# A change to a kernel

A Trainium2 kernel in Tile for eight cores. Each change is traced through the code before it is run; then its result is given, and at the end why.

## The inputs

From the reference program:

~~~python
D_MODEL = 1024
BATCH = 1
SEQ = 512
DEPTH = 2
D_FF = 4 * D_MODEL
EPS = 1e-6
NEG_BIG = -1e30
M_HEADS = 4
M_DIM = D_MODEL // 16
M_WIDTH = M_HEADS * M_DIM
M_CONV = 4
M_CHUNK = 128
A_HEADS = 4
A_DIM = D_MODEL // 16
A_WIDTH = A_HEADS * 2 * A_DIM
ROT_DIM = A_DIM // 4
ROPE_THETA = 500000.0
Q_BLOCK = 128
H_HEADS = 4
H_DK = D_MODEL // 16
H_DV = D_MODEL // 16
H_WIDTH = H_HEADS * H_DV
H_CHUNK = 64
D_MIX = M_WIDTH + A_WIDTH + H_WIDTH
M_COLS = 4 * M_WIDTH + 2 * M_HEADS
A_COLS = 3 * A_WIDTH
H_COLS = 4 * H_WIDTH
D_IN = M_COLS + A_COLS + H_COLS
kernel_name = 'hymba_style_mlstm_diffattn_hgrn2'
_drawn_inputs = setup_float32
def setup_float32(seed: int = 0) -> dict:
    key = jax.random.key(0)
    ks = jax.random.split(key, 20)
    f32 = jnp.float32
    nrm = lambda k, shp, s: jax.random.normal(k, shp, f32) * s
    f_bias = jnp.broadcast_to(jnp.linspace(3.0, 6.0, M_HEADS, dtype=f32), (DEPTH, M_HEADS))
    mlstm_gate_b = jnp.stack([nrm(ks[4], (DEPTH, M_HEADS), 0.1), f_bias + nrm(ks[5], (DEPTH, M_HEADS), 0.1)], axis=1)
    return {
        'x': jax.random.normal(ks[0], (BATCH, SEQ, D_MODEL), f32),
        'norm1_g': 1.0 + nrm(ks[1], (DEPTH, D_MODEL), 0.02),
        'w_in': nrm(ks[2], (DEPTH, D_MODEL, D_IN), D_MODEL ** -0.5),
        'mlstm_conv_w': nrm(ks[3], (DEPTH, M_CONV, 2 * M_WIDTH), M_CONV ** -0.5),
        'mlstm_gate_b': mlstm_gate_b,
        'mlstm_norm_g': 1.0 + nrm(ks[6], (DEPTH, M_DIM), 0.02),
        'diff_q_norm_g': 1.0 + nrm(ks[7], (DEPTH, A_DIM), 0.02),
        'diff_k_norm_g': 1.0 + nrm(ks[8], (DEPTH, A_DIM), 0.02),
        'diff_lambda': nrm(ks[9], (DEPTH, 4, A_DIM), 0.1),
        'diff_subln_g': 1.0 + nrm(ks[10], (DEPTH, 2 * A_DIM), 0.02),
        'hgrn_lb_param': nrm(ks[11], (DEPTH, H_HEADS * H_DK), 1.0),
        'hgrn_norm_g': 1.0 + nrm(ks[12], (DEPTH, H_DV), 0.02),
        'w_out': nrm(ks[13], (DEPTH, D_MIX, D_MODEL), D_MIX ** -0.5),
        'norm2_g': 1.0 + nrm(ks[14], (DEPTH, D_MODEL), 0.02),
        'w_up': nrm(ks[15], (DEPTH, D_MODEL, D_FF), D_MODEL ** -0.5),
        'w_down': nrm(ks[16], (DEPTH, D_FF, D_MODEL), D_FF ** -0.5),
    }
def setup_float32(seed=0):
    import zlib
    import numpy as np
    out = dict(_drawn_inputs(seed))
    spreads = {}
    factors = {'mlstm_norm_g': 8.0,
     'diff_q_norm_g': 4.968,
     'diff_k_norm_g': 4.705,
     'diff_subln_g': 4.471,
     'hgrn_lb_param': 3.101,
     'hgrn_norm_g': 8.0}
    for name, (base, spread) in spreads.items():
        noise = np.random.default_rng([zlib.crc32(name.encode()), seed]).standard_normal(out[name].shape)
        drawn = base * np.exp(spread * noise) if base else spread * noise
        out[name] = __import__('jax').numpy.asarray(drawn.astype(out[name].dtype))
    for name, factor in factors.items():
        out[name] = (out[name] * factor).astype(out[name].dtype)
    return out
def setup_inputs():
    return {k: jnp.asarray(v).astype(jnp.bfloat16) for k, v in setup_float32(0).items()}
~~~

## The kernel

This version passes the check below. Parts that the changes do not touch are left out, as marked.

~~~python
import math
import ml_dtypes
import numpy as np
import concourse.bass as bass
import concourse.tile as tile
from concourse import mybir
AF = mybir.ActivationFunctionType
ALU = mybir.AluOpType
AX = mybir.AxisListType
BF = mybir.dt.bfloat16
F32 = mybir.dt.float32
G8 = [list(range(8))]
T = 512
EPS = 1e-6
# ... lines 15 to 23 left out
def _consts():
# ... lines 25 to 33 left out
    perm = np.zeros((128, 128), np.float32)
# ... lines 35 to 42 left out
    bo = np.zeros((128, 128), np.float32)
    bo[:64, :64] = 1.0 / 64
    bo[64:, 64:] = 1.0 / 64
    neg = np.where(i[None, :] > i[:, None], -1e30, 0.0).astype(np.float32)
# ... lines 47 to 63 left out
    c["B"] = np.concatenate(
# ... lines 65 to 67 left out
        axis=1,
# ... lines 69 to 71 left out
def kernel(tc, ins, outs):
# ... lines 73 to 82 left out
    with tc.tile_pool(name="sb", bufs=1) as sb, tc.tile_pool(name="wk", bufs=2) as wk, tc.tile_pool(
        name="ps", bufs=8, space=bass.MemoryType.PSUM
    ) as ps, tc.manual_schedule(engines={mybir.EngineType.PE, mybir.EngineType.SP}):
        nc.scalar.preload_act_table_set("natural_log_exp_and_others")
        def pt(name):
            return ps.tile([128, 512], F32, name=name, tag="b")
        def ptb(name):
            return ps.tile([128, 1024], BF, name=name, tag="b")
        V, S, PE, POOL = nc.vector, nc.scalar, nc.tensor, nc.gpsimd
        def warm(n, p):
            for _ in range(n):
                PE.matmul(p[:], cid[:], filler[:], start=True, stop=True)
# ... lines 95 to 97 left out
        cid = sb.tile([128, 128], BF, name="cid")
# ... lines 99 to 108 left out
        win = [sb.tile([128, 8, 514], BF, name=f"win{l}") for l in range(2)]
# ... lines 110 to 117 left out
        cA_d = nc.inline_tensor(C["A"], name="c_A")
# ... lines 119 to 190 left out
        onesf = sb.tile([128, 128], F32, name="onesf")
# ... lines 192 to 205 left out
        identf = sb.tile([128, 128], F32, name="identf")
        V.tensor_copy(identf[:], cid[:])
        sst = sb.tile([128, 4], F32, name="sst0")
# ... lines 209 to 216 left out
        def xtok(xa, k, b):
            return bf(xa[b // 2])[:, k, 128 * (b % 2) : 128 * (b % 2) + 128]
        def bf(t):
            return t[:].bitcast(BF)
        xall = x_tiles("0")
        xres = sb.tile([128, 512], F32, name="xres0")
        def first_res():
            p = ptb("xot")
            for b in range(4):
                PE.transpose(p[:, b * 128 : (b + 1) * 128], xo[:, b, :], cid[:])
            PE.transpose(p[:, 512:516], spo[:], cid[0:4, 0:4])
            V.tensor_copy(xres[:], p[:, 0:512])
            V.tensor_copy(gcol[:, 8:12], p[:, 512:516])
        def first_x(xlo=None):
            first_stats((0, 1))
            for k in range(8):
# ... lines 233 to 236 left out
                for h in range(2):
                    ph = p[:, 256 * h : 256 * h + 256]
                    xh = bf(xall[h])[:, k, 0:256]
                    if xlo is not None or k % 4 == 3:
                        S.activation(xh, ph, AF.Copy, scale=g)
                    else:
                        V.tensor_scalar(xh, ph, g, None, op0=ALU.mult)
                    if xlo is not None:
                        V.scalar_tensor_tensor(xlo[h][:, k, :], ph, g, xh, op0=ALU.mult, op1=ALU.subtract)
                if xlo is None and k == 3:
                    first_stats((2,))
            first_stats((2, 3) if xlo is not None else (3,))
        pc = sb.tile([128, 16], F32, name="pc")
        rb = sb.tile([128, 768], F32, name="rb")
        nlam = sb.tile([128, 2], F32, name="nlam")
        dg = sb.tile([128, 2, 4, 128], BF, name="dg")
        def small_cols():
            p = ptb("spt")
            PE.transpose(p[:, 0:16], sp[:], cid[0:16, 0:16])
            V.tensor_copy(pc[:], p[:, 0:16])
        def small_rows(n):
            for a in range(0, n, 512):
                m = min(512, n - a)
                p = pt("rbp")
                PE.matmul(p[:, 0:m], ones[0:1, :], rowp[:, a : a + m], start=True, stop=True)
                S.copy(rb[:, a : a + m], p[:, 0:m])
        def params_a():
            small_cols()
            V.tensor_scalar(pc[:, 0:2], pc[:, 0:2], 0.125, None, op0=ALU.mult)
            small_rows(768)
            lp = sb.tile([128, 4, 64], F32, name="lp")
            rl = rb[:, 0:512].rearrange("p (a two d) -> p a two d", two=2, d=64)
            POOL.tensor_tensor(lp[:], rl[:, :, 0, :], rl[:, :, 1, :], op=ALU.mult)
            ls = sb.tile([128, 4], F32, name="ls")
            V.tensor_reduce(ls[:], lp[:], axis=AX.X, op=ALU.add)
            S.activation(ls[:], ls[:], AF.Exp)
            for l in range(2):
                V.tensor_tensor(nlam[:, l : l + 1], ls[:, 2 * l + 1 : 2 * l + 2], ls[:, 2 * l : 2 * l + 1], op=ALU.subtract)
                li = 0.8 - 0.6 * math.exp(-0.3 * l)
                V.tensor_scalar(nlam[:, l : l + 1], nlam[:, l : l + 1], -li, None, op0=ALU.add)
                POOL.tensor_scalar(
                    rb[:, 512 + 128 * l : 640 + 128 * l], rb[:, 512 + 128 * l : 640 + 128 * l], 1.0 - li, None, op0=ALU.mult
                )
        def lower_bound(p0, p1, shape, nm):
            mx = sb.tile(shape, F32, name=nm + "mx")
            e = [sb.tile(shape, F32, name=f"{nm}e{i}") for i in range(2)]
            V.tensor_tensor(mx[:], p0, p1, op=ALU.max)
            V.tensor_tensor(e[0][:], p0, mx[:], op=ALU.subtract)
            V.tensor_tensor(e[1][:], p1, mx[:], op=ALU.subtract)
            for i in range(2):
                S.activation(e[i][:], e[i][:], AF.Exp)
            V.tensor_tensor(mx[:], e[0][:], e[1][:], op=ALU.add)
            V.reciprocal(mx[:], mx[:])
            lb = sb.tile(shape, F32, name=nm + "lb")
            V.tensor_tensor(lb[:], e[1][:], mx[:], op=ALU.mult)
            return lb, e[0], mx
        def rstd_act(out, in_, scale, eps=True):
            if eps:
                S.activation(out, in_, AF.Ln, scale=scale, bias=epst[0 : in_.shape[0], :])
            else:
                S.activation(out, in_, AF.Ln, scale=scale)
            S.activation(out, out, AF.Exp, scale=-0.5)
        def rstd_into(r, ss, power, hs=slice(0, 4)):
            S.activation(r[:, hs], ss[:, hs], AF.Ln, scale=1.0 / 1024, bias=epst[:])
            S.activation(r[:, hs], r[:, hs], AF.Exp, scale=power)
        def token_rstd(ss, nm, power):
            r = sb.tile([128, 4], F32, name="tr" + nm, tag="tr")
            rstd_into(r, ss, power)
            return r
        def diag4(cols, nm):
            d = sb.tile([128, 4, 128], F32, name="d4" + nm, tag="d4")
            V.tensor_tensor(
                d[:], identf[:].unsqueeze(1).to_broadcast([128, 4, 128]),
                cols[:].unsqueeze(2).to_broadcast([128, 4, 128]), op=ALU.mult,
            )
            return d[:].rearrange("p b t -> p (b t)")
        def rank_sum(xh, ss, h):
            n = xh.shape[2] - 128
            V.tensor_reduce(
                ss[:, 2 * h + 2 - n : 2 * h + 2], xh[:, :, 128:].rearrange("p r b -> p b r"), axis=AX.X, op=ALU.add
            )
        def project(p, w, c0, xa, h, extra=None):
            hs = slice(256 * h, 256 * h + 256)
            for k in range(8):
                PE.matmul(p[:, hs], w[:, k, c0 : c0 + 128], bf(xa[h])[:, k, 0:256], start=k == 0, stop=extra is None and k == 7)
                if extra is not None:
                    PE.matmul(p[:, hs], w[:, k, c0 : c0 + 128], extra[h][:, k, :], start=False, stop=k == 7)
        def project_tok(w, xa, b):
            p = pt("ptok")
            for k in range(8):
                PE.matmul(p[:, 0:322], xtok(xa, k, b), w[:, k, 192:514], start=k == 0, stop=k == 7)
            return p
        def row_cast(p, cols, b0, n):
            r = wk.tile([128, 8], BF, name="rhl", tag="rhl")
            V.tensor_copy(r[:, 0:n], cols[:, b0 : b0 + n])
            V.tensor_tensor(r[:, 4 : 4 + n], cols[:, b0 : b0 + n], r[:, 0:n], op=ALU.subtract)
            for i in range(2):
                d = wk.tile([128, n, 128], BF, name="rd", tag=f"rd{i}")
                V.tensor_tensor(
                    d[:], cid[:].unsqueeze(1).to_broadcast([128, n, 128]),
                    r[:, 4 * i : 4 * i + n].unsqueeze(2).to_broadcast([128, n, 128]), op=ALU.mult,
                )
                PE.matmul(p, ones[:], d[:].rearrange("p b t -> p (b t)"), start=i == 0, stop=i == 1)
        def row_tile(nm):
            return sb.tile([128, 512], F32, name="rs" + nm, tag="rs")
        def row_rstd(rc, rs, h):
            p = pt("prs")
            row_cast(p[:, 0:256], rc, 2 * h, 2)
            S.copy(rs[:, 256 * h : 256 * h + 256], p[:, 0:256])
        def out_t(tok, mixT, h):
            p = ptb("mt")
            for j in range(2):
                PE.transpose(p[:, j * 128 : (j + 1) * 128], tok[:, 2 * h + j, :], cid[:])
            V.tensor_copy(mixT[:, 256 * h : 256 * h + 256], p[:, 0:256])
        def mixer_a(l, xa, sst, tok, mixT, sfx, pre=None):
            w = win[l]
            xlo = None
            if l == 0:
                xlo = [sb.tile([128, 8, 256], BF, name=f"xlo{h}", tag=f"gath{h}") for h in range(2)]
# ... lines 356 to 462 stand in the diff
                else:
                    V.tensor_copy(at[:, 0:n], ap_[:, 0:n])
                o = pt("po")
                for j in range(i + 1):
                    PE.matmul(o[:, 0:128], at[:, j * 128 : (j + 1) * 128], v[:, j, :], start=j == 0, stop=j == i)
                osq = wk.tile([128, 128], F32, name="osq", tag="f4")
                ss = wk.tile([128, 1], F32, name="ss", tag="ss")
                S.activation(osq[:], o[:, 0:128], AF.Square, accum_out=ss[:])
                rstd_act(ss[:], ss[:], 1.0 / 128)
# ... lines 472 to 485 stand in the diff
            cmask2 = cB[:, 1536:1920].rearrange("p (a t) -> p a t", a=12)
            negm = cB[:, 2048:2176]
            def st(shape, dt, nm, **kw):
                return sb.tile(shape, dt, name=nm + sfx, tag="B" + nm, **kw)
            G = st([128, 4, 130], F32, "G")
            L3 = st([128, 4, 64], F32, "L3")
            vh = st([128, 4, 2, 65], BF, "vh")
            gi = st([128, 4, 2], F32, "gi")
            AT = st([128, 2, 2, 128], BF, "AT")
            nrc = st([128, 4], F32, "nrc")
            ub = st([128, 516], BF, "ub")
            POOL.memset(vh[:, :, :, 64:65], 1.0)
            POOL.memset(ub[:, 0:3], 0.0)
            def tok_post(b, p):
                rcb = rc[:, b : b + 1]
                V.tensor_scalar(nrc[:, b : b + 1], rcb, -1.0, None, op0=ALU.mult)
                S.activation(L3[:, b, :], p[:, 0:64], AF.Exp, scale=nrc[:, b : b + 1])
                S.activation(G[:, b, :], p[:, 64:194], AF.Copy, scale=rcb)
            def tok_rest(b, p):
                S.activation(
                    vh[:, b, :, 0:64], p[:, 194:322].rearrange("p (a d) -> p a d", a=2), AF.Copy, scale=rc[:, b : b + 1]
                )
            lh = st([128, 2, 2, 64], BF, "lh")
            ll = st([128, 2, 2, 64], BF, "ll")
            l2 = st([128, 4, 64], F32, "l2")
            ld = st([128, 4, 64], F32, "ld")
            def forget(b0, b1):
                bs, n = slice(b0, b1), b1 - b0
                e = L3[:, bs, :]
                bh = lambda t: t[:].rearrange("p j h d -> p h j d")[:, b0 // 2 : b1 // 2]
                hj = lambda t: t.rearrange("p (h j) d -> p h j d", j=2)
                V.tensor_scalar(e, e, 1e17, None, op0=ALU.min)
                if l == 0:
                    S.activation(ld[:, bs, :], e, AF.Ln, bias=1.0)
                    V.tensor_scalar(bh(lh), hj(ld[:, bs, :]), -1.0, None, op0=ALU.mult)
                    for h in range(b0 // 2, b1 // 2):
# ... lines 522 to 524 left out
                else:
                    V.tensor_tensor(l2[:, bs, :], e, lbr[0][:].unsqueeze(1).to_broadcast([128, n, 64]), op=ALU.mult)
                    S.activation(e, e, AF.Ln, bias=1.0)
                    S.activation(l2[:, bs, :], l2[:, bs, :], AF.Ln, bias=1.0)
                    V.tensor_tensor(bh(lh), hj(l2[:, bs, :]), hj(e), op=ALU.subtract)
                    POOL.tensor_tensor(ld[:, bs, :], l2[:, bs, :], e, op=ALU.subtract)
                    V.tensor_tensor(bh(ll), hj(ld[:, bs, :]), bh(lh), op=ALU.subtract)
# ... lines 532 to 540 left out
            def gates(b0, b1):
                bs, n = slice(b0, b1), b1 - b0
                V.tensor_tensor(gi[:, bs, :], G[:, bs, 128:130], gb.unsqueeze(1).to_broadcast([128, n, 2]), op=ALU.add)
                fx = gi[:, bs, 1]
                V.scalar_tensor_tensor(ax[:, bs], fx, -1.0, fx, op0=ALU.mult, op1=ALU.max)
                S.activation(ax[:, bs], ax[:, bs], AF.Exp, scale=-1.0)
                S.activation(ax[:, bs], ax[:, bs], AF.Ln, bias=1.0)
                V.scalar_tensor_tensor(lfm[:, bs], fx, 0.0, ax[:, bs], op0=ALU.min, op1=ALU.subtract)
                c0 = max(b0, 1)
                V.tensor_tensor_scan(
                    lfc[:, c0:b1], lfm[:, c0 - 1 : b1 - 1], zr[:, c0:b1], lfc[:, c0 - 1 : c0], op0=ALU.add, op1=ALU.add
                )
            def gate_sum(b0, b1):
                bs = slice(b0, b1)
                pF = pt("pF")
                PE.matmul(pF[:, bs], trif[:], lfm[:, bs], start=True, stop=False)
                PE.matmul(pF[:, bs], onesf[:], lfc[:, bs], start=False, stop=True)
                V.tensor_copy(Fc[:, bs], pF[:, bs])
                V.tensor_tensor(gc[:, bs], gi[:, bs, 0], Fc[:, bs], op=ALU.subtract)
                V.tensor_scalar(gk[:, bs], gc[:, bs], -math.log(32.0), None, op0=ALU.add)
            def gate_max(b0, b1):
                pr = pt("pr")
                for b in range(b0, b1):
                    PE.transpose(pr[0:1, 128 * b : 128 * b + 128], gc[:, b : b + 1], identf[:])
                ts = slice(128 * b0, 128 * b1)
                V.tensor_tensor_scan(
                    mrow[:, ts], pr[0:1, ts], nrow[:, ts], 0.0 if b0 == 0 else mrow[:, 128 * b0 - 1 : 128 * b0], op0=ALU.max, op1=ALU.max
                )
            xqf = wk.tile([128, 2, 256], F32, name="xqf", tag="f2", bufs=2)
            def hgrn_in(h):
                ts = slice(256 * h, 256 * h + 256)
                for a in range(2):
                    ps_ = slice(64 * a, 64 * a + 64)
                    V.tensor_tensor(xqf[64 * h : 64 * h + 64, a, :], pqf[ps_, ts], rs[ps_, ts], op=ALU.mult)
            def conv_in(h):
                V.tensor_tensor(
                    ub[:, 3 + 256 * h : 259 + 256 * h], pm[:, 256 * h : 256 * h + 256], rs[:, 256 * h : 256 * h + 256], op=ALU.mult
                )
            def conv(h):
                for j in range(4):
                    PE.matmul(
                        pcv[:, 256 * h : 256 * h + 256], dg[:, l, j, :], ub[:, j + 256 * h : j + 256 * h + 256], start=j == 0, stop=j == 3
# ... lines 583 to 585 left out
            def out_gates():
                th = st([128, 4, 128], F32, "th")
                S.activation(th[:], G[:, :, 0:128], AF.Tanh, scale=0.5)
                V.scalar_tensor_tensor(
                    sgo[:], th[:, :, 0:64], 1.0, rb[:, 64 * l : 64 * l + 64].unsqueeze(1).to_broadcast([128, 4, 64]), op0=ALU.add, op1=ALU.mult
                )
                V.scalar_tensor_tensor(sgg[:], th[:, :, 64:128], 1.0, xg[:], op0=ALU.add, op1=ALU.mult)
            if l == 0:
                first_x()
                pm, pqf = pt("pmqk"), pt("pqf")
                for h in range(2):
                    project(pm, w, 0, xa, h)
                rc = sb.tile([128, 4], F32, name="rc0b", tag="rc")
                rstd_into(rc, sst, -0.5)
                rs = row_tile("0")
                for h in range(2):
                    row_rstd(rc, rs, h)
                    conv_in(h)
                small_cols()
                small_rows(388)
                POOL.tensor_scalar(rb[:, 0:256], rb[:, 0:256], 0.5, None, op0=ALU.mult)
                for i in range(2):
                    for j in range(4):
                        POOL.tensor_scalar(dg[:, i, j, :], cid[:], pc[:, 4 * i + j : 4 * i + j + 1], None, op0=ALU.mult)
                for b in range(4):
                    p_ = project_tok(w, xa, b)
                    tok_post(b, p_)
                    if b < 3:
                        tok_rest(b, p_)
                forget(0, 4)
                gates(0, 4)
                tok_rest(3, p_)
                S.preload_act_table_set("exp_and_others")
                pcv = pt("pcv")
                for h in range(2):
                    conv(h)
                project(pqf, w, 128, xa, 0)
                gate_sum(0, 4)
# ... lines 624 to 630 stand in the diff
                tok_rest(0, ptoks[0])
                tok_post(1, ptoks[1])
                rank_sum(xa[1], sst, 1)
                rstd_into(rc, sst, -0.5, slice(2, 4))
                tok_rest(1, ptoks[1])
                forget(0, 2)
                gates(0, 2)
                pcv = pt("pcv")
                conv(0)
                p2 = project_tok(w, xa, 2)
                row_rstd(rc, rs, 1)
                tok_post(2, p2)
                tok_rest(2, p2)
                p3 = project_tok(w, xa, 3)
                tok_post(3, p3)
                gate_sum(0, 2)
                project(pm, w, 0, xa, 1)
                gate_max(0, 2)
                forget(2, 4)
                gates(2, 4)
                tok_rest(3, p3)
                S.preload_act_table_set("exp_and_others")
                conv_in(1)
                project(pqf, w, 128, xa, 1)
# ... lines 655 to 657 left out
            POOL.tensor_tensor(
                xg[:], G[:, :, 64:128], rb[:, 128 + 64 * l : 192 + 64 * l].unsqueeze(1).to_broadcast([128, 4, 64]), op=ALU.mult
            )
            POOL.memset(AT[:], 0.0)
            tc_ = wk.tile([128, 512], F32, name="tc", tag="f1", bufs=2)
            S.activation(tc_[:], pcv[:], AF.Tanh, scale=0.5)
# ... lines 664 to 668 left out
            tq = wk.tile([128, 2, 256], F32, name="tq", tag="f2", bufs=2)
            S.activation(tq[:], xqf[:], AF.Tanh, scale=0.5)
            q2 = st([128, 256], BF, "q2")
            k2 = st([128, 256], BF, "k2")
            V.scalar_tensor_tensor(kb[:], tc_[64:128, :], 1.0, pcv[64:128, :], op0=ALU.add, op1=ALU.mult)
            V.scalar_tensor_tensor(qk[:], tc_[0:64, :], 1.0, pcv[0:64, :], op0=ALU.add, op1=ALU.mult)
            V.scalar_tensor_tensor(q2[:], tq[:, 0, :], 1.0, xqf[:, 0, :], op0=ALU.add, op1=ALU.mult)
            if l == 0:
                V.tensor_scalar(k2[:], tq[:, 1, :], -0.25, 0.25, op0=ALU.mult, op1=ALU.add)
            else:
                V.tensor_scalar(k2[:], tq[:, 1, :], omc[1], omc[0], op0=ALU.mult, op1=ALU.add)
            E = st([128, 2, 8, 128], BF, "E")
            EC = st([128, 256], BF, "EC")
            def decay(j):
                ea, eb = pt("ea"), pt("eb")
# ... lines 684 to 689 left out
                S.activation(E[:, j, 0:4, :], ea[:].rearrange("p (a t) -> p a t", a=4), AF.Exp)
                S.activation(E[:, j, 4:8, :], eb[:].rearrange("p (a t) -> p a t", a=4), AF.Exp)
            W = []
            def weight(j):
                w_ = sb.tile([128, (4 - j) * 128], F32, name=f"W{j}" + sfx, tag=("rs2", "act", "BW2", "BW3")[j])
                S.activation(w_[:], spot[j], AF.Exp, scale=-1.0, bias=gk[:, j : j + 1])
                W.append(w_)
            Ps = []
            def scores(j):
                n = (4 - j) * 128
                s = pt("pS")
                PE.matmul(s[:, 0:n], kb[:, 128 * j : 128 * j + 128], qk[:, 128 * j :], start=True, stop=True)
                P = st([128, 512], BF, f"P{j}")
                V.tensor_tensor(P[:, 0:n], s[:, 0:n], W[j][:], op=ALU.mult)
                Ps.append(P)
            decay(0)
            ec = pt("ec")
# ... lines 707 to 712 left out
            ):
                hs = slice(64 * h, 64 * h + 64)
# ... lines 715 to 719 left out
            S.activation(EC[:], ec[:, 0:256], AF.Exp)
# ... lines 721 to 723 left out
            pM = [pt(f"pM{i}") for i in range(3)]
            spot = [pM[0][:, 0:512], pM[1][:, 0:384], pM[2][:, 0:256], pM[1][:, 384:512]]
            for j in range(4):
                PE.matmul(spot[j], ones[0:1, :], mrow[:, 128 * j :], start=True, stop=False)
                PE.matmul(spot[j][:, 0:128], cid[:], negm, start=False, stop=True)
            pmc = pt("pmc")
# ... lines 730 to 732 left out
            V.tensor_tensor(enm[:], pmc[:, 0:4], Fc[:], op=ALU.add)
            V.tensor_scalar(enm[:], enm[:], -40.0, None, op0=ALU.max)
            for j in range(4):
                weight(j)
                scores(j)
            S.activation(enm[:], enm[:], AF.Exp, scale=-1.0)
            S.preload_act_table_set("natural_log_exp_and_others")
            X = st([128, 2, 8, 128], BF, "X")
            qv = q2[:].rearrange("p (j t) -> p j t", j=2)
            kv = k2[:].rearrange("p (j t) -> p j t", j=2)
            for li, m in enumerate(LEVELS):
                eng = POOL if m in (16, 2) else V
                for side, src in ((0, kv), (1, qv)):
                    sl = lambda a: a.rearrange("p j (b s m) -> p j b s m", s=2, m=m)[:, :, :, side, :]
                    eng.tensor_tensor(sl(X[:, :, li, :]), sl(E[:, :, li, :]), sl(src), op=ALU.mult)
# ... lines 748 to 753 left out
            def intra(h):
# ... lines 755 to 758 left out
                for j in range(2):
# ... lines 760 to 765 left out
                    for li in range(6):
                        for b in range(0, 128, 32):
                            bs = slice(b, b + 32)
# ... lines 769 to 780 left out
                for a in range(4):
                    bs = slice(32 * a, 32 * a + 32)
# ... lines 783 to 798 left out
            def output(h):
# ... lines 800 to 806 left out
                bs = slice(2 * h, 2 * h + 2)
# ... lines 808 to 837 left out
            for h in range(2):
                bs = slice(2 * h, 2 * h + 2)
# ... lines 840 to 844 left out
        def gather(cc, sem, dst, src):
            return cc.remote_dma_broadcast_einops(dst[:], src, remote_sem=sem, repeat="R p f -> S p R f")
# ... lines 847 to 851 left out
        def send_x(cc, sem, xr, gain, dst, nm, h):
# ... lines 853 to 857 left out
            return gather(cc, sem, dst, xb[:])
        lbr, omc = [], []
        pre = None
        for l in range(2):
            mixT = sb.tile([128, 512], BF, name=f"mixT{l}", tag="mixT")
            xg2 = sb.tile([128, 512], F32, name=f"xg2{l}", tag="part")
            tok = sb.tile([128, 4, 128], BF, name=f"tok{l}", tag="tok")
# ... lines 865 to 868 left out
            def arm_b():
# ... lines 870 to 873 left out
                if l == 0:
                    load_win_b(1)
                    lbr.append(lower_bound(rb[:, 256:320], rb[:, 320:384], [128, 64], "lbr")[0])
                    _, e_, r_ = lower_bound(pc[:, 8:9], pc[:, 9:10], [128, 1], "lbc")
# ... lines 878 to 887 left out
            HS = [slice(0, 256), slice(256, 512)]
            xres2 = sb.tile([128, 512], F32, name=f"xres2{l}", tag="xres2")
            POOL.tensor_scalar(xg2[:], xres[:], gcol[:, 8 + l : 9 + l], None, op0=ALU.mult)
# ... lines 891 to 895 left out
            def up(h, between=lambda m: None):
                if h == 1:
                    rank_sum(x2[1], ss2, 1)
                for m in range(4):
                    between(m)
                    p = pt("pup")
# ... lines 902 to 905 left out
                    r = wk.tile([128, 256], BF, name="r", tag="r")
                    S.activation(r[:], p[:, 0:256], AF.Relu)
                    V.tensor_tensor(act[:, m, HS[h]], r[:], r[:], op=ALU.mult)
            with tc.collective(replica_groups=G8, shared_outs=[t[:] for t in mixall + x2], sems=4) as cc:
                s_ = cc.sems
                def w_out(h, inc):
                    cc.wait_inc(s_[h], inc, acquire=[mixall[h][:]])
                    p = pt("pwo")
# ... lines 914 to 916 left out
                    V.scalar_tensor_tensor(
                        bf(xb)[:, 0:256], p[:, 0:256], gcol[:, 8 + l : 9 + l], xg2[:, HS[h]], op0=ALU.mult, op1=ALU.add
                    )
                    V.tensor_tensor(xres2[:, HS[h]], p[:, 0:256], xres[:, HS[h]], op=ALU.add)
                    return xb
                xb0 = w_out(0, gather(cc, s_[0], mixall[0], mixT[:, HS[0]]))
                incx = [gather(cc, s_[2], x2[0], xb0[:])]
                out_t(tok, mixT, 1)
                inc1 = gather(cc, s_[1], mixall[1], mixT[:, HS[1]])
                warm(7, pt("idle"))
                cc.wait_inc(s_[2], incx[0], acquire=[x2[0][:]])
                state = []
                def second_half(m):
                    if m == 1:
                        state.append(w_out(1, inc1))
                    elif m == 2:
                        xb = state[0]
                        p = pt("pss")
# ... lines 935 to 937 left out
                        incx.append(gather(cc, s_[3], x2[1], xb[:]))
                up(0, second_half)
                cc.wait_inc(s_[3], incx[1], acquire=[x2[1][:]])
            dump(f"x1{l}", xres2[:])
            def down(h, between=None):
                for m in range(8):
                    if between is not None and m == 5:
                        between()
                    p = pt("pdn")
# ... lines 947 to 952 left out
                    else:
                        S.copy(part[:, h, m, :], p[:, 0:256])
            def reduce(h, out):
                p = pt("psum")
                for k in range(8):
                    PE.matmul(p[:, 0:256], cid[:], prt[h][:, k, :], start=k == 0, stop=k == 7)
                y = wk.tile([128, 256], F32, name="y", tag="y")
                V.tensor_tensor(y[:], p[:, 0:256], rs2[:, HS[h]], op=ALU.mult)
                V.tensor_tensor(out, y[:], xres2[:, HS[h]], op=ALU.add)
            prt = [sb.tile([128, 8, 256], BF, name=f"prt{l}{h}", tag=f"gath{h}") for h in range(2)]
            if l == 0:
                xres = sb.tile([128, 512], F32, name=f"xresn{l}", tag="xresn")
                xall = x_tiles(f"n{l}")
                sst = sb.tile([128, 4], F32, name="sst1")
                dsts = xall
            else:
# ... lines 969 to 971 left out
                dsts = fin
            with tc.collective(replica_groups=G8, shared_outs=[t[:] for t in prt] + [t[:] if l == 0 else t for t in dsts], sems=4) as cc:
                s_ = cc.sems
                def exchange(h):
                    return cc.remote_dma_broadcast_einops(prt[h][:], part[:, h, :, :], remote_sem=s_[h], rearrange="R p S f -> S p R f")
                incf = {}
                def finish(h):
                    if l == 0:
                        reduce(h, xres[:, HS[h]])
                        def send():
                            incf[h] = send_x(cc, s_[2 + h], xres[:, HS[h]], gcol[:, 11:12], xall[h], f"c{l}", h)
                        return send
                    xb = sb.tile([128, 256], BF, name=f"xf{h}", tag=f"xb{h}")
                    reduce(h, xb[:])
                    def send():
                        p = ptb("pfin")
                        for b in range(2):
                            PE.transpose(p[:, b * 128 : (b + 1) * 128], xb[:, b * 128 : (b + 1) * 128], cid[:])
                        fo = sb.tile([128, 2, 128], BF, name=f"fo{h}")
                        V.tensor_copy(fo[:], p[:, 0:256].rearrange("p (b d) -> p b d", b=2))
                        incf[h] = cc.remote_dma_broadcast_einops(
                            fin[h], fo[:], remote_sem=s_[2 + h], repeat="R p b d -> S p b (R d)"
                        )
                    return send
                def first_half():
                    rank_sum(xall[0], sst, 0)
                    rc = sb.tile([128, 4], F32, name="rc1", tag="rc")
                    rstd_into(rc, sst, -0.5, slice(0, 2))
# ... lines 1000 to 1006 stand in the diff
                prs = pt("prs2")
                row_cast(prs[:], token_rstd(ss2, f"m{l}", -1.0), 0, 4)
                rs2 = sb.tile([128, 512], F32, name=f"rs2{l}", tag="rs2")
                S.copy(rs2[:], prs[:])
                cc.wait_inc(s_[0], inc0, acquire=[prt[0][:]])
                down(1, finish(0))
                inc1 = exchange(1)
                cc.wait_inc(s_[2], incf[0], acquire=[dsts[0][:] if l == 0 else dsts[0]])
                if l == 0:
                    pre = first_half()
                else:
# ... lines 1018 to 1028 stand in the diff
                nc.sync.dma_start(out=outs[0][0, 256:512, :].rearrange("(b p) d -> p b d", p=128), in_=fin[1])
~~~

## The check

Each version is built for the chip and then run in the instruction-level simulator with its race detector on. The run must end, and the outputs must be finite and agree with the reference within bounds. A version can fail by a data race, a semaphore race, a deadlock, NaN or inf, wrong values, a read of memory that it has not written, or a refusal by the build. The simulator fills memory that was never written with NaN and refuses most reads of bytes that still belong to an earlier tile. Tile gives a tile its slot at its first write; tiles of one tag take their slots in the order in which the code first writes them, while other ready work may be reordered; a deadlock over slots is found when the kernel is built.

## Change 1, to the kernel above

~~~diff
--- before.py
+++ after.py
@@ -356,107 +356,106 @@
                 first_x(xlo)
             cosT, sinT = cT[:, 0:512], cT[:, 512:1024]
             perm, bo, neg = cA[:, 0:128], cA[:, 128:256], cA[:, 256:384]
-            if l == 0:
-                pk, pq = pt("pk"), pt("pq")
-                for p_, c0 in ((pk, 128), (pq, 0)):
-                    for h in range(2):
-                        project(p_, w, c0, xa, h, xlo)
-                first_res()
-                rc = sb.tile([128, 4], F32, name="rc0a", tag="rc")
-                rstd_into(rc, sst, -0.5)
-            else:
-                (pq, pk), ptoks, rc, _ = pre
-                rank_sum(xa[1], sst, 1)
-                rstd_into(rc, sst, -0.5, slice(2, 4))
-                project(pk, w, 128, xa, 1)
-                project(pq, w, 0, xa, 1)
+            g0 = [pc[:, 2 * j + l : 2 * j + l + 1] for j in range(2)]
             e4 = sb.tile([128, 4], F32, name="e4" + sfx, tag="Ae4")
-            V.tensor_scalar(e4[:], sst[:], EPS / 1024, EPS * EPS, op0=ALU.mult, op1=ALU.add)
-            ed = diag4(e4, "a" + sfx)
-            if l == 0:
-                params_a()
-            g0 = [pc[:, 2 * j + l : 2 * j + l + 1] for j in range(2)]
-            us, sqs, pgs = {}, {}, {}
-            for j, p_ in ((1, pk), (0, pq)):
-                us[j] = wk.tile([128, 512], F32, name="qu", tag="f0", bufs=2)
-                S.copy(us[j][:], p_[:])
-                sqs[j] = wk.tile([128, 512], BF, name="qsq", tag="qsq", bufs=2)
-                S.activation(sqs[j][:], us[j][:], AF.Square)
-                pgs[j] = wk.tile([128, 128], F32, name="pg", tag="pg", bufs=2)
-                POOL.tensor_scalar(pgs[j][:], perm, g0[j], None, op0=ALU.mult)
+            ed = sb.tile([128, 4, 128], F32, name="ed" + sfx, tag="d4")
+            us = [wk.tile([128, 512], F32, name="qu", tag="f0", bufs=2) for j in range(2)]
+            sqs = [wk.tile([128, 512], BF, name="qsq", tag="qsq", bufs=2) for j in range(2)]
+            t1s = [wk.tile([128, 512], F32, name="t1", tag="f1", bufs=2) for j in range(2)]
+            t2s = [wk.tile([128, 512], F32, name="t2", tag="f2", bufs=2) for j in range(2)]
+            rk = wk.tile([128, 512], F32, name="qr", tag="f3", bufs=1)
             qf = sb.tile([128, 512], F32, name="qf" + sfx, tag="Aqf")
             kf = sb.tile([128, 512], F32, name="kf" + sfx, tag="Akf")
-            mk = pt("mk")
-            PE.matmul(mk[:], onesf[:], ed, start=True, stop=False)
-            rots = {1: pt("rot1")}
-            PE.matmul(rots[1][:], pgs[1][:], us[1][:], start=True, stop=True)
-            PE.matmul(mk[:], bo, sqs[1][:], start=False, stop=True)
-            rk = wk.tile([128, 512], F32, name="qr", tag="f3", bufs=1)
-            rstd_act(rk[:], mk[:], 1.0, eps=False)
-            rots[0] = pt("rot0")
-            PE.matmul(rots[0][:], pgs[0][:], us[0][:], start=True, stop=True)
-            mq = pt("mq")
-            for b in range(4):
-                PE.matmul(mq[:, 2 * b : 2 * b + 2], sqs[0][:, b * 128 : (b + 1) * 128], bo[:, 0:128:64], start=True, stop=True)
             qs = sb.tile([128, 4, 2], F32, name="qs" + sfx, tag="Aqs")
-            V.tensor_tensor(
-                qs[:], mq[:, 0:8].rearrange("p (b c) -> p b c", c=2), e4[:].unsqueeze(2).to_broadcast([128, 4, 2]), op=ALU.add
-            )
-            rstd_act(qs[:], qs[:], 1.0, eps=False)
-            for j in (1, 0):
-                t1 = wk.tile([128, 512], F32, name="t1", tag="f1", bufs=2)
-                V.scalar_tensor_tensor(t1[:], us[j][:], g0[j], cosT, op0=ALU.mult, op1=ALU.mult)
-                t2 = wk.tile([128, 512], F32, name="t2", tag="f2", bufs=2)
-                V.tensor_tensor(t2[:], rots[j][:], sinT, op=ALU.mult)
-                V.tensor_tensor((qf, t1)[j][:], t1[:], t2[:], op=ALU.add)
-                if j == 1:
-                    V.tensor_tensor(kf[:], t1[:], rk[:], op=ALU.mult)
             v = sb.tile([128, 4, 128], BF, name="v" + sfx, tag="Av")
-            if l == 1:
-                for b in range(2):
-                    S.activation(v[:, b, :], ptoks[b][:, 64:192], AF.Copy, scale=rc[:, b : b + 1])
-            pv = pt("pv")
-            for b in range(2 * l, 4):
-                for k in range(8):
-                    PE.matmul(
-                        pv[:, b * 128 : (b + 1) * 128], xtok(xa, k, b), w[:, k, 256:384],
-                        start=k == 0, stop=k == 7,
-                    )
-            for b in range(2 * l, 4):
-                S.activation(v[:, b, :], pv[:, b * 128 : (b + 1) * 128], AF.Copy, scale=rc[:, b : b + 1])
+            pgs = []
+            def gains():
+                for j in range(2):
+                    pgs.append(wk.tile([128, 128], F32, name="pg", tag="pg", bufs=2))
+                    POOL.tensor_scalar(pgs[j][:], perm, g0[j], None, op0=ALU.mult)
+            def norm_eps(b0, b1):
+                bs, n = slice(b0, b1), b1 - b0
+                V.tensor_scalar(e4[:, bs], sst[:, bs], EPS / 1024, EPS * EPS, op0=ALU.mult, op1=ALU.add)
+                V.tensor_tensor(
+                    ed[:, bs, :], identf[:].unsqueeze(1).to_broadcast([128, n, 128]),
+                    e4[:, bs].unsqueeze(2).to_broadcast([128, n, 128]), op=ALU.mult,
+                )
+            def copies(b0, b1, pk, pq):
+                ts = slice(128 * b0, 128 * b1)
+                for j, p_ in ((1, pk), (0, pq)):
+                    S.copy(us[j][:, ts], p_[:, ts])
+                    S.activation(sqs[j][:, ts], us[j][:, ts], AF.Square)
+            def rope(b0, b1, mk, mq, rots):
+                bs, ts, n = slice(b0, b1), slice(128 * b0, 128 * b1), b1 - b0
+                PE.matmul(mk[:, ts], onesf[:], ed[:, bs, :].rearrange("p b t -> p (b t)"), start=True, stop=False)
+                PE.matmul(rots[1][:, ts], pgs[1][:], us[1][:, ts], start=True, stop=True)
+                PE.matmul(mk[:, ts], bo, sqs[1][:, ts], start=False, stop=True)
+                rstd_act(rk[:, ts], mk[:, ts], 1.0, eps=False)
+                PE.matmul(rots[0][:, ts], pgs[0][:], us[0][:, ts], start=True, stop=True)
+                for b in range(b0, b1):
+                    PE.matmul(mq[:, 2 * b : 2 * b + 2], sqs[0][:, b * 128 : (b + 1) * 128], bo[:, 0:128:64], start=True, stop=True)
+                V.tensor_tensor(
+                    qs[:, bs, :], mq[:, 2 * b0 : 2 * b1].rearrange("p (b c) -> p b c", c=2),
+                    e4[:, bs].unsqueeze(2).to_broadcast([128, n, 2]), op=ALU.add,
+                )
+                rstd_act(qs[:, bs, :], qs[:, bs, :], 1.0, eps=False)
+                for j in (1, 0):
+                    t1, t2 = t1s[j], t2s[j]
+                    V.scalar_tensor_tensor(t1[:, ts], us[j][:, ts], g0[j], cosT[:, ts], op0=ALU.mult, op1=ALU.mult)
+                    V.tensor_tensor(t2[:, ts], rots[j][:, ts], sinT[:, ts], op=ALU.mult)
+                    V.tensor_tensor((qf, t1)[j][:, ts], t1[:, ts], t2[:, ts], op=ALU.add)
+                    if j == 1:
+                        V.tensor_tensor(kf[:, ts], t1[:, ts], rk[:, ts], op=ALU.mult)
+            def project_v(b0, b1, pv):
+                for b in range(b0, b1):
+                    for k in range(8):
+                        PE.matmul(
+                            pv[:, b * 128 : (b + 1) * 128], xtok(xa, k, b), w[:, k, 256:384],
+                            start=k == 0, stop=k == 7,
+                        )
+                for b in range(b0, b1):
+                    S.activation(v[:, b, :], pv[:, b * 128 : (b + 1) * 128], AF.Copy, scale=rc[:, b : b + 1])
             def scores(i, idle=0):
                 n = (i + 1) * 128
-                es, dgs = [], []
+                e = [wk.tile([128, 512 if i > 1 else 256], BF, name="e", tag=f"e{i // 2}", bufs=4) for c in range(2)]
+                mx = wk.tile([128, 2], F32, name="mx", tag="mx", bufs=4)
+                sm = wk.tile([128, 2], F32, name="sm", tag="sm", bufs=4)
+                if i < 2:
+                    p = pt("psc")
+                    s = [p[:, n * c : n * c + n] for c in range(2)]
+                else:
+                    s = [pt("psc")[:, 0:n] for c in range(2)]
                 for c in range(2):
-                    s = pt("psc")
-                    warm(idle * (1 - c), s)
+                    warm(idle * (1 - c), p if i < 2 else None)
                     cb = 64 * c
-                    PE.matmul(s[:, 0:n], qf[cb : cb + 64, i * 128 : n], kf[cb : cb + 64, 0:n], start=True, stop=False)
-                    PE.matmul(s[:, i * 128 : n], cid[:], neg, start=False, stop=True)
-                    mx = wk.tile([128, 1], F32, name="mx", tag="mx", bufs=8)
-                    V.tensor_reduce(mx[:], s[:, 0:n], axis=AX.X, op=ALU.max, negate=True)
-                    e = wk.tile([128, 512], BF, name="e", tag="e", bufs=6)
-                    sm = wk.tile([128, 1], F32, name="sm", tag="sm", bufs=8)
-                    qsc = qs[:, i, c : c + 1]
-                    V.tensor_tensor(mx[:], mx[:], qsc, op=ALU.mult)
-                    S.activation(e[:, 0:n], s[:, 0:n], AF.Exp, bias=mx[:], scale=qsc, accum_out=sm[:])
-                    V.reciprocal(sm[:], sm[:])
-                    dg = wk.tile([128, 128], BF, name="dgr", tag="dgr", bufs=6)
-                    if c == 0:
-                        V.tensor_scalar(dg[:], cid[:], sm[:], None, op0=ALU.mult)
-                    else:
-                        V.tensor_scalar(dg[:], cid[:], sm[:], nlam[:, l : l + 1], op0=ALU.mult, op1=ALU.mult)
-                    es.append(e)
-                    dgs.append(dg)
-                return es, dgs
-            def values(i, es, dgs, idle=0):
+                    PE.matmul(s[c], qf[cb : cb + 64, i * 128 : n], kf[cb : cb + 64, 0:n], start=True, stop=False)
+                    PE.matmul(s[c][:, i * 128 : n], cid[:], neg, start=False, stop=True)
+                    if i >= 2:
+                        V.tensor_reduce(mx[:, c : c + 1], s[c], axis=AX.X, op=ALU.max, negate=True)
+                        V.tensor_tensor(mx[:, c : c + 1], mx[:, c : c + 1], qs[:, i, c : c + 1], op=ALU.mult)
+                if i < 2:
+                    V.tensor_reduce(mx[:], p[:, 0 : 2 * n].rearrange("p (c s) -> p c s", c=2), axis=AX.X, op=ALU.max, negate=True)
+                    V.tensor_tensor(mx[:], mx[:], qs[:, i, :], op=ALU.mult)
+                for c in range(2):
+                    S.activation(
+                        e[c][:, 0:n], s[c], AF.Exp, bias=mx[:, c : c + 1], scale=qs[:, i, c : c + 1], accum_out=sm[:, c : c + 1]
+                    )
+                return e, sm
+            def weights(i, sm):
+                V.reciprocal(sm[:], sm[:])
+                dgs = wk.tile([128, 2, 128], BF, name="dgr", tag="dgr", bufs=3)
+                V.tensor_scalar(dgs[:, 0, :], cid[:], sm[:, 0:1], None, op0=ALU.mult)
+                V.tensor_scalar(dgs[:, 1, :], cid[:], sm[:, 1:2], nlam[:, l : l + 1], op0=ALU.mult, op1=ALU.mult)
+                return dgs
+            def values(i, es, sm, idle=0):
                 n = (i + 1) * 128
+                dgs = weights(i, sm)
                 ap_ = pt("pat")
                 warm(idle, ap_)
                 for j in range(i + 1):
                     js = slice(j * 128, (j + 1) * 128)
                     for c in range(2):
-                        PE.matmul(ap_[:, js], es[c][:, js], dgs[c][:], start=c == 0, stop=c == 1)
+                        PE.matmul(ap_[:, js], es[c][:, js], dgs[:, c, :], start=c == 0, stop=c == 1)
                 at = wk.tile([128, 512], BF, name="at", tag="at")
                 if i % 2 == 0:
                     S.copy(at[:, 0:n], ap_[:, 0:n])
@@ -472,14 +471,47 @@
                 V.scalar_tensor_tensor(
                     tok[:, i, :], o[:, 0:128], ss[:], rb[:, 512 + 128 * l : 640 + 128 * l], op0=ALU.mult, op1=ALU.mult
                 )
-            sc1 = scores(1, 4)
-            sc0 = scores(0)
+            if l == 0:
+                pk, pq = pt("pk"), pt("pq")
+                for p_, c0 in ((pk, 128), (pq, 0)):
+                    for h in range(2):
+                        project(p_, w, c0, xa, h, xlo)
+                first_res()
+                rc = sb.tile([128, 4], F32, name="rc0a", tag="rc")
+                rstd_into(rc, sst, -0.5)
+                norm_eps(0, 4)
+                params_a()
+                gains()
+                copies(0, 4, pk, pq)
+                rope(0, 4, pt("mk"), pt("mq"), [pt("rot0"), pt("rot1")])
+                project_v(0, 4, pt("pv"))
+                sc1 = scores(1, 4)
+                sc0 = scores(0)
+            else:
+                (pq, pk), rc, rs_in = pre
+                gains()
+                norm_eps(0, 2)
+                copies(0, 2, pk, pq)
+                mk, mq, rots, pv = pt("mk"), pt("mq"), [pt("rot0"), pt("rot1")], pt("pv")
+                rope(0, 2, mk, mq, rots)
+                project_v(0, 2, pv)
+                rs_in()
+                rank_sum(xa[1], sst, 1)
+                rstd_into(rc, sst, -0.5, slice(2, 4))
+                norm_eps(2, 4)
+                project(pk, w, 128, xa, 1)
+                project(pq, w, 0, xa, 1)
+                copies(2, 4, pk, pq)
+                sc1 = scores(1)
+                rope(2, 4, mk, mq, rots)
+                sc0 = scores(0)
+                project_v(2, 4, pv)
             sc3 = scores(3)
+            sc2 = scores(2)
             values(1, *sc1)
             values(0, *sc0)
-            sc2 = scores(2)
             out_t(tok, mixT, 0)
-            values(3, *sc3, 2)
+            values(3, *sc3)
             values(2, *sc2)
         def mixer_b(l, xa, sst, tok, mixT, sfx, pre=None):
             w = win[l]
@@ -624,7 +656,11 @@
                 project(pqf, w, 128, xa, 1)
                 first_res()
             else:
-                (pm, pqf), ptoks, rc, rs = pre
+                (pm, pqf), rc, x_in = pre
+                rs = row_tile("1")
+                row_rstd(rc, rs, 0)
+                ptoks = [project_tok(w, xa, b) for b in range(2)]
+                x_in()
                 conv_in(0)
                 hgrn_in(0)
                 tok_post(0, ptoks[0])
@@ -1000,7 +1036,7 @@
                     pf = [pt("pre0"), pt("pre1")]
                     for i in range(2):
                         project(pf[i], win[1], 128 * i, xall, 0)
-                    return pf, [], rc, row_tile("1")
+                    return pf, rc
                 down(0)
                 inc0 = exchange(0)
                 up(1)
@@ -1018,11 +1054,12 @@
                     nc.sync.dma_start(out=outs[0][0, 0:256, :].rearrange("(b p) d -> p b d", p=128), in_=fin[0])
                 cc.wait_inc(s_[1], inc1, acquire=[prt[1][:]])
                 finish(1)()
+                def x_in():
+                    cc.wait_inc(s_[3], incf[1], acquire=[dsts[1][:] if l == 0 else dsts[1]])
                 if l == 0:
-                    row_rstd(pre[2], pre[3], 0)
-                    for b in range(2):
-                        pre[1].append(project_tok(win[1], xall, b))
-                cc.wait_inc(s_[3], incf[1], acquire=[dsts[1][:] if l == 0 else dsts[1]])
+                    pre = (*pre, x_in)
+                else:
+                    x_in()
             if l == 0:
                 dump(f"x2{l}", xres[:])
             else:
~~~

### Trace

1. Hunks in order.
 - Hunk 1 (`mixer_a` body): preamble becomes helpers `gains`, `norm_eps`, `copies`, `rope`, `project_v`, sliced by block; `e4`, `ed` (tag d4), `us` f0, `sqs`, `t1s` f1, `t2s` f2, `rk` f3, `qs`, `v`. `scores` puts both heads of i<2 in one bank, `e` gets tags e0/e1 (4 each), `mx`/`sm` become [128,2], and `dgr` becomes [128,2,128] with 3 bufs.
 - Hunk 2: calls for l=0 and l=1; l=1 unpacks `(pq, pk), rc, rs_in = pre`.
 - Hunk 3 (`mixer_b`): creates `rs`, `ptoks` itself, then calls `x_in()`.
 - Hunk 4: `first_half` returns `pf, rc`.
 - Hunk 5: the `s_[3]` wait becomes closure `x_in`, called at once for l=1 and by the next layer's mixers for l=0.

2. Tuple shapes. `first_half` gives `(pf, rc)`; `pre = (*pre, x_in)` gives `(pf, rc, x_in)`. Both mixers unpack three. `pf[0]` used columns 0:128 and `pf[1]` 128:256; `mixer_a` names them pq (c0=0) and pk (c0=128), `mixer_b` pm and pqf, matching the later `project` calls. Consistent.

3. New names before writes. `g0` slices `pc` before `params_a`, but only as an address; the first reads are in `gains()` and `rope`, and `params_a()` precedes both at l=0. `pgs` is appended j=0 then j=1, so `pgs[1]` is the k side, as `us[1]` is. `rc` is a local of `mixer_a`, assigned before `project_v` runs in either branch.

4. Halves of `mk`. Is `start=True` on `mk[:, 256:512]` harmful to columns 0:256? The Trainium skill's PSUM page says the first matmul clears written bits, not data, over the whole bank. The first half has already taken its last add (`bo`, `stop=True`), so only its data matters, and that stays. `rots[1]` between the two `mk` matmuls is another bank. The same holds for `mq` (columns 0:4, then 4:8) and `pv`: every group is complete before the next starts.

5. `scores(1)`: p columns 0:256 for c=0, 256:512 for c=1, 2 KiB exactly. The c=0 group (qk, then `neg` at 128:256) ends before c=1 starts. The `neg` matmul for c=1 addresses `s[1][:,128:256]`, bits set by its own first matmul. `warm(4, p)` writes all 512 columns before c=0 and is overwritten by start. For i=2 and 3, `warm(0, None)` loops zero times. For i=0, n=128 and the reduce reads 0:256, all written. `accum_out=sm[:, c]` fills both columns before `reciprocal`.

6. PSUM slots at l=1 in `mixer_a`. First writes: pk, pq (earlier), mk, rot1, rot0, mq, pv: seven. `scores(1)` takes an eighth. `scores(0)` needs a ninth; pk and pq are last read by `copies(2, 4)`, written earlier than `scores(1)`, with PE projections before it. mk, mq and the rots end in `rope(2,4)` before `scores(0)` too. No cycle. At l=0 the same seven plus one psc, with pk and pq freed by `copies(0,4)`. SBUF rings: e1 needs 2+2 of 4, e0 2+2 of 4, sm 4 of 4, dgr three slots with each use consumed in `values`. These rings hold.

7. Data order at l=1. `scores(1)` reads qf 128:256 and kf 0:256, all from `rope(0,2)`. `rank_sum(xa[1])` and both `project(...,1)` come after `rs_in()`. `project_v(0,2)` uses xtok blocks 0 and 1, in `xa[0]` only. `norm_eps(0,2)` reads sst 0:2, written by `rank_sum(xall[0], sst, 0)`. In `mixer_b`, `row_rstd(rc, rs, 0)` uses rc 0:2, and `x_in()` precedes `rank_sum(xa[1])`. So the wait is placed early enough, provided it works where it now stands.

8. What does `x_in` see when called? Python closures bind at call time. The call comes from the mixers of the next trip of `for l in range(2)`, so kernel's `l` is 1, not 0. `cc`, `s_`, `incf` and `dsts` are reassigned only later in that trip, so they are still layer 0's second collective and `xall`, provided the mixer calls precede the w_out collective (the arm lines are left out, but `out_t(tok, mixT, 1)` there needs the mixers done).

9. With `l == 1` the expression `dsts[1][:] if l == 0 else dsts[1]` yields `xall[1]` itself, a tile object, not an access pattern. The other calls pass `[x2[0][:]]`, `[prt[0][:]]`, and `shared_outs` also takes `t[:]` for layer 0's tiles; only `fin`, used directly as DMA `in_`, goes bare. Whether `acquire` accepts a bare tile is not shown by any printed line.

10. Which scope? The layer 0 collective opens `with tc.collective(..., sems=4) as cc:`; `x_in` for l=0 is only defined in it. The block exits with the increments `incf[1]` on `s_[3]` unwaited and `xall[1]` among its `shared_outs` not acquired. Both calls of `cc.wait_inc` are then traced after the exit, on a collective that is closed. Before the change, every printed wait stood inside its `with`.

11. Are there two waits for one increment? `mixer_a` and `mixer_b` each trace `x_in()` once, apparently in separate arms for different cores, while the lines of the branch are left out. So one `incf[1]` is spent by two traced waits. At run time each core would make one, but a builder that counts waits per semaphore would see two. The Trainium skill does not say how this is treated.

12. The build is the first place where steps 9 to 11 meet: an operand of another kind, a pending increment at collective exit, a wait on a closed collective. If the builder allowed all three, the code otherwise traces clean: steps 4 to 7 closed PSUM, slots and data order. Failing that, released semaphores would give a semaphore race or a hang.

13. Forecast: the arithmetic and slot plan are sound; the riskiest element is the deferred `cc.wait_inc` in `x_in`, with the late-bound `l` and the closed collective. A refusal at build is the likeliest failure, though acceptance is possible because the rule lies in unseen builder behaviour.

Verdict before the run: the build refuses it (chance of passing: 42 in 100).

### Result

The version failed with a data race.

~~~text
concourse.bass_interp.WorkerRaceCondition: Worker process crashed during simulation: 1 (exit code 1), 2 (exit code 1), 3 (exit code 1), 4 (exit code 1)
Worker 1 raised bass_rust.PsumBankConflict: PSUM bank conflict (core 0): PE WRITE(psc_1105) and the earlier PE WRITE(psc_1105) both use PSUM bank 6, partitions 0-31, and nothing orders them: the earlier instruction is PE instruction #296 and engine PE is only synchronized with PE instructions through #223. PSUM collision: two Tensor Engine matmuls from different row tiles (stationary operands at SBUF partitions 0 and 64, tiling mode 64x128) write the same PSUM bank quadrant (partitions 0-127 and 0-127) without ordering. The PE array runs different row tiles of one tiling mode concurrently; on  [cut]
Prior Instruction I-1110 :  PE Matmult wait:S[DVE_88]>=84 out=[dt.float32@psc_1105_set:[[512, 128], [1, 256]]] in=[dt.float32@kfA0_929_set:[[512, 64], [1, 256]], dt.float32@qfA0_928_set+128:[[512, 64], [1, 128]]] start_tensor_calc=True stop_tensor_calc=False tile_size=(64, 128) tile_position=(0, 0)  layer=timed_kernel
Current Instruction I-1112 :  PE Matmult out=[dt.float32@psc_1105_set+256:[[512, 128], [1, 256]]] in=[dt.float32@kfA0_929_set+32768:[[512, 64], [1, 256]], dt.float32@qfA0_928_set+32896:[[512, 64], [1, 128]]] start_tensor_calc=True stop_tensor_calc=False tile_size=(64, 128) tile_position=(64, 0)  layer=timed_kernel
Prior Instruction Traceback:
File "kernel.py", line 921, in kernel
arm_a()
File "kernel.py", line 902, in arm_a
mixer_a(l, xall, sst, tok, mixT, f"A{l}", pre)
File "kernel.py", line 488, in mixer_a
sc1 = scores(1, 4)
File "kernel.py", line 431, in scores
PE.matmul(s[c], qf[cb : cb + 64, i * 128 : n], kf[cb : cb + 64, 0:n]
~~~

## Trying a fix

The printed part of the message names two PE writes to `psc_1105`, bank 6. I-1110 is head 0 of `scores(1, 4)`, row tile (0, 0), columns 0:256. I-1112 is head 1, `out=...+256`, row tile (64, 0), columns 256:512. Change 1 set this off with `s = [p[:, n * c : n * c + n] for c in range(2)]`; before it each head called `pt("psc")`. Disjoint columns do not help: the Trainium skill's PSUM page has two row tiles of one tiling mode writing one bank and quadrant collide, and queue order is all Tile gives these two PE writes. The `neg` matmul between them adds no wait. `scores(0)` repeats the slip at both layers. Each head therefore needs its own live bank, and each bank its own reduce. The joint `mx` multiply can stay.

~~~diff
--- before.py
+++ after.py
@@ -421,19 +421,15 @@
                 mx = wk.tile([128, 2], F32, name="mx", tag="mx", bufs=4)
                 sm = wk.tile([128, 2], F32, name="sm", tag="sm", bufs=4)
-                if i < 2:
-                    p = pt("psc")
-                    s = [p[:, n * c : n * c + n] for c in range(2)]
-                else:
-                    s = [pt("psc")[:, 0:n] for c in range(2)]
+                p = [pt("psc") for c in range(2)]
+                s = [p[c][:, 0:n] for c in range(2)]
                 for c in range(2):
-                    warm(idle * (1 - c), p if i < 2 else None)
+                    warm(idle * (1 - c), p[c])
                     cb = 64 * c
                     PE.matmul(s[c], qf[cb : cb + 64, i * 128 : n], kf[cb : cb + 64, 0:n], start=True, stop=False)
                     PE.matmul(s[c][:, i * 128 : n], cid[:], neg, start=False, stop=True)
+                    V.tensor_reduce(mx[:, c : c + 1], s[c], axis=AX.X, op=ALU.max, negate=True)
                     if i >= 2:
-                        V.tensor_reduce(mx[:, c : c + 1], s[c], axis=AX.X, op=ALU.max, negate=True)
                         V.tensor_tensor(mx[:, c : c + 1], mx[:, c : c + 1], qs[:, i, c : c + 1], op=ALU.mult)
                 if i < 2:
-                    V.tensor_reduce(mx[:], p[:, 0 : 2 * n].rearrange("p (c s) -> p c s", c=2), axis=AX.X, op=ALU.max, negate=True)
                     V.tensor_tensor(mx[:], mx[:], qs[:, i, :], op=ALU.mult)
                 for c in range(2):
~~~

Both live `psc` tiles hold different banks, so the two row tiles no longer meet. At layer 1 seven PSUM tiles precede `scores(1)`, whose second tile is the ninth; `copies(2, 4)`, traced earlier, frees `pk` and `pq`. `scores(0)` follows `rope(2, 4)`, which frees `mk`, `mq` and the rots, so no slot cycle appears. SBUF is unchanged. The main risk is hidden at layer 1: `x_in` waits after its collective has closed, with `l` bound late. Chance of passing: 62 in 100.

The patched version deadlocked.

~~~text
concourse.bass_interp.DeadlockException: Deadlock detected!
Tile psc_2220 (needed by I-2224, InstMatmult from kernel.py::428) is waiting for a slot of tag 'b' of pool 'ps' (bufs=8); all of that tag's slots are held by mk_2148, mq_2149, pre0_1576, pre1_1577, psc_2219, pv_2152, rot0_2150, rot1_2151.
If the tiles on a line above must be live at the same time, raise bufs= for their tag or give some of them another tag.
Core 0, ins I-2225, InstMatmult from kernel.py::429 deadlocked waiting for instruction I-2224, InstMatmult from kernel.py::428 to start in instruction I-2225
Core 0, ins I-2226, InstTensorReduce from kernel.py::430 deadlocked waiting for instruction I-2224, InstMatmult from kernel.py::428 to complete in instruction I-2226
[cut]
~~~

### A second try, on top of the first

Core 0 now stops on slots, and the patch brought that about. `psc_2220` is head 1 of layer 1's `scores(1)`, whose head 0 holds `psc_2219`. The other seven slots hold `pre0`, `pre1`, `mk`, `mq`, `rot0`, `rot1` and `pv`. The first forecast counted on `copies(2, 4)` to free `pre0` and `pre1`. The message lists both as held; likely, since both mixers read them and appear to stand in different arms, they are released only after the join. `mk`, `mq` and the rots wait for `rope(2, 4)`, `pv` for `project_v(2, 4)`, all behind `scores(1)` on PE. A slot must come free earlier. `pv` can give it: its halves share nothing, so each can take its own tile, and `scores(1)` keeps its early place. The message's tail is cut.

~~~diff
--- before.py
+++ after.py
@@ -489,7 +489,7 @@
                 norm_eps(0, 2)
                 copies(0, 2, pk, pq)
-                mk, mq, rots, pv = pt("mk"), pt("mq"), [pt("rot0"), pt("rot1")], pt("pv")
+                mk, mq, rots = pt("mk"), pt("mq"), [pt("rot0"), pt("rot1")]
                 rope(0, 2, mk, mq, rots)
-                project_v(0, 2, pv)
+                project_v(0, 2, pt("pv"))
                 rs_in()
                 rank_sum(xa[1], sst, 1)
@@ -502,5 +502,5 @@
                 rope(2, 4, mk, mq, rots)
                 sc0 = scores(0)
-                project_v(2, 4, pv)
+                project_v(2, 4, pt("pv"))
             sc3 = scores(3)
             sc2 = scores(2)
~~~

The first `pv` is last read by the copies into `v` inside `project_v(0, 2)`, before `scores(1)`. Then `pre0`, `pre1`, `mk`, `mq` and two rots are six, and two `psc` tiles make exactly eight. `rope(2, 4)` starts no new tile and frees four before `scores(0)`, and the second `pv` comes after that. The count has no slack at `scores(1)`. The deferred wait in `x_in`, on a closed collective, remains the larger risk, since its data order may not yet have been reached. Chance of passing: 66 in 100.

The patched version passed the check.

The pass bears out separate banks for the two heads. With the first `pv` released, the tiles that the deadlock message names count to eight at `scores(1)`. The patch was not run on a chip. The patch cures both faults. It gives up the shared bank and its joint reduce for `i < 2`, and splits `pv` at layer 1. The first forecast's "frees `pk` and `pq`" was false: both stayed held. Its "no slot cycle appears" was false too, since the second tile of `scores(1)` is first written before `rope(2, 4)` can free anything. That this lasts until the join is a guess at left-out lines. The deferred `x_in` did no harm here.

## Why change 1 failed

Matmuls from different row tiles may not write one bank and quadrant at once; the Trainium skill's PSUM page gives the rule. `s = pt("psc")` inside the loop over c protected these lines.

A slot's release must not lie behind the write that waits for it. Before the change, the last reads of `mk`, `mq` and the rots needed no matmul after `scores(1, 4)`.

Such a collision on a chip gives error 1004 or wrong sums. Whether the full-array `neg` matmul issued between the pair would separate them there was not run.

The trace in hindsight. Step 5 went wrong: "The c=0 group (qk, then `neg` at 128:256) ends before c=1 starts." It took queue order for completion and weighed only the written bits and the 2 KiB fit. The line `cb = 64 * c`, with operands of 64 partitions, already showed two row tiles, and step 1 had noted "both heads of i<2 in one bank". Step 12's "steps 4 to 7 closed PSUM" falls with it.

Step 6 also erred in counting `pk` and `pq` as freed by `copies(2, 4)`: the deadlock message shows both still held at layer 1. With one bank for both heads its eighth tile just fitted; with two, the first try's patch ran out. The patched version releases the first `pv` sooner. Step 13's "the arithmetic and slot plan are sound" was therefore too strong.

Steps 9 to 12 built the forecast on the deferred `x_in`. The failing version reached simulation with that closure, its bare `dsts[1]`, the call after the `with` and both arms, so the build refused none of them and the verdict was wrong; the patched version passed with them. As called here, `cc.wait_inc` declares a coming count and makes this core's later accesses of the acquired buffers wait; it executes nothing itself, in arms too, so two arms announcing one count are not two runtime waits. Step 12's semaphore race or hang is unsupported. Step 8's late binding is right and did no harm. Steps 2, 3, 4 and 7 hold.

To carry over. When a change packs several matmul outputs into one PSUM tile, compare the start partitions of their operands: outputs from different row tiles of one tiling mode (here 0 and 64, mode 64x128) that share a bank and a quadrant need separate banks, or a wait or an explicit drain between them; disjoint columns and program order are not enough. Recount the slots once they have them, and count a tile as held until something shows its release.
